# A change to a kernel

A Trainium2 kernel in raw Bass. Each change is traced through the code before it is run; then its result is given, and at the end why.

## The inputs

From the reference program:

~~~python
D_MODEL = 1024
BATCH = 1
SEQ = 256
DEPTH = 1
GDN_HEADS = 8
GDN_DK = 128
GDN_DV = 128
GDN_CONV = 4
GDN_CHUNK = 64
NSA_HEADS = 8
NSA_GROUPS = 2
NSA_DH = 128
CMP_BLOCK = 32
CMP_STRIDE = 16
CMP_HIDDEN = 256
SEL_BLOCK = 64
SEL_TOPN = 16
WINDOW = 512
NSA_Q_BLOCK = 32
FORCE_BONUS = 1000.0
REL_BUCKETS = 32
REL_MAX_DIST = 1024
FFN_HIDDEN = ((8 * D_MODEL + 3 * 256 - 1) // (3 * 256)) * 256
NORM_EPS = 1e-6
GDN_QK_W = GDN_HEADS * GDN_DK
GDN_V_W = GDN_HEADS * GDN_DV
NSA_W = NSA_HEADS * NSA_DH
NSA_KV_W = NSA_GROUPS * NSA_DH
IN_SPLITS = (GDN_QK_W, GDN_QK_W, GDN_V_W, GDN_V_W, GDN_HEADS, GDN_HEADS,
             NSA_W, 6 * NSA_KV_W, 3 * NSA_HEADS, 2 * D_MODEL)
IN_WIDTH = sum(IN_SPLITS)
kernel_name = "hybrid_gdn_nsa_gated_merge_swiglu"
_drawn_inputs = setup_inputs
def setup_inputs(seed: int = 0) -> dict:
    key = jax.random.key(seed)
    ks = jax.random.split(key, 21)
    L = DEPTH
    f32 = jnp.float32
    def nrm(k, shape, scale):
        return jax.random.normal(k, shape, f32) * scale
    dt = jnp.exp(jax.random.uniform(ks[5], (L, GDN_HEADS), f32, math.log(1e-3), math.log(1e-1)))
    return {
        "x": nrm(ks[0], (BATCH, SEQ, D_MODEL), 1.0),
        "norm1_w": 1.0 + nrm(ks[1], (L, D_MODEL), 0.02),
        "w_in": nrm(ks[2], (L, D_MODEL, IN_WIDTH), D_MODEL ** -0.5),
        "conv_w": nrm(ks[3], (L, GDN_CONV, 2 * GDN_QK_W + GDN_V_W), GDN_CONV ** -0.5),
        "a_log": jnp.log(jax.random.uniform(ks[4], (L, GDN_HEADS), f32, 1.0, 16.0)),
        "dt_bias": dt + jnp.log(-jnp.expm1(-dt)),
        "gdn_norm_w": 1.0 + nrm(ks[6], (L, GDN_DV), 0.02),
        "cmp_pe": nrm(ks[7], (L, 2, CMP_BLOCK, NSA_DH), 0.02),
        "cmp_w1": nrm(ks[8], (L, 2, CMP_BLOCK * NSA_DH, CMP_HIDDEN), (CMP_BLOCK * NSA_DH) ** -0.5),
        "cmp_w2": nrm(ks[9], (L, 2, CMP_HIDDEN, NSA_DH), CMP_HIDDEN ** -0.5),
        "q_norm_w": 1.0 + nrm(ks[10], (L, NSA_DH), 0.02),
        "k_norm_w": 1.0 + nrm(ks[11], (L, 3, NSA_DH), 0.02),
        "rel_bias": nrm(ks[12], (REL_BUCKETS, NSA_HEADS), 0.5),
        "w_proj_a": nrm(ks[13], (L, GDN_V_W, D_MODEL), GDN_V_W ** -0.5),
        "w_proj_b": nrm(ks[14], (L, NSA_W, D_MODEL), NSA_W ** -0.5),
        "w_out": nrm(ks[15], (L, D_MODEL, D_MODEL), D_MODEL ** -0.5),
        "norm2_w": 1.0 + nrm(ks[16], (L, D_MODEL), 0.02),
        "w_gate": nrm(ks[17], (L, D_MODEL, FFN_HIDDEN), D_MODEL ** -0.5),
        "w_up": nrm(ks[18], (L, D_MODEL, FFN_HIDDEN), D_MODEL ** -0.5),
        "w_down": nrm(ks[19], (L, FFN_HIDDEN, D_MODEL), FFN_HIDDEN ** -0.5),
    }
def setup_inputs(seed=0):
    import zlib
    import numpy as np
    out = dict(_drawn_inputs(seed))
    spreads = {}
    factors = {'norm1_w': 4.28,
     'gdn_norm_w': 8.0,
     'cmp_pe': 43.521,
     'q_norm_w': 8.0,
     'k_norm_w': 8.0,
     'norm2_w': 13.517,
     'rel_bias': 4.98}
    for name, (base, spread) in spreads.items():
        noise = np.random.default_rng([zlib.crc32(name.encode()), seed]).standard_normal(out[name].shape)
        drawn = base * np.exp(spread * noise) if base else spread * noise
        out[name] = jnp.asarray(drawn.astype(out[name].dtype))
    for name, factor in factors.items():
        out[name] = (out[name] * factor).astype(out[name].dtype)
    return out
~~~

## The kernel

This version passes the check below. Parts that the changes do not touch are left out, as marked.

~~~python
import math
from contextlib import ExitStack
import concourse.bass as bass
import numpy as np
from concourse import mybir
D_MODEL, SEQ = 1024, 256
HEADS, DH = 8, 128
GROUPS = 2
CMP_BLOCK, CMP_STRIDE, CMP_HIDDEN = 32, 16, 256
NCMP = SEQ // CMP_STRIDE - CMP_BLOCK // CMP_STRIDE + 1
CONV = 4
REL_BUCKETS, REL_MAX_DIST = 32, 1024
FFN = ((8 * D_MODEL + 3 * 256 - 1) // (3 * 256)) * 256
EPS = 1e-6
P = 128
TT = SEQ // P
KT = D_MODEL // P
CW = 256
# ... lines 19 to 28 left out
ROW_N1, ROW_N2, ROW_GDN, ROW_QN, ROW_KN, ROW_PE = 0, KT, 2 * KT, 2 * KT + 1, 2 * KT + 2, 2 * KT + 5
NROWS = ROW_PE + 2 * CMP_BLOCK
# ... lines 31 to 46 left out
CHUNKS = weight_chunks()
# ... lines 48 to 51 left out
UNSPLIT = ("cmpk", "cmpv")
# ... lines 53 to 56 left out
BANK_USE, COPY_NO, BANK_USER = {}, {}, []
# ... lines 58 to 66 left out
NRAW = 3
# ... lines 68 to 73 left out
SPLIT = [n for n, (k, _) in enumerate(CHUNKS) if k not in UNSPLIT]
# ... lines 75 to 84 left out
GRING = 3
# ... lines 86 to 133 left out
def hybrid_block(nc, x, norm1_w, w_in, conv_w, a_log, dt_bias, gdn_norm_w, cmp_pe, cmp_w1, cmp_w2,
# ... lines 135 to 139 left out
    with ctx:
# ... lines 141 to 152 left out
        NSPL = 2
        raw = [own(f"raw{i}", [P, KT, CW]) for i in range(NRAW)]
        w_hi = [own(f"w_hi{i}", [P, KT, CW], f32r) for i in range(NSPL)]
        w_lo = [own(f"w_lo{i}", [P, KT, CW], f32r) for i in range(NSPL)]
# ... lines 157 to 172 left out
        x_sb = ar(0, "x_sb", (P, TT, D_MODEL))
        xn_sb = ar(1, "xn_sb", (P, TT, D_MODEL))
# ... lines 175 to 223 left out
        ones = own("ones", [P, 4])
# ... lines 225 to 231 left out
        cols_b = own("cols_b", [P, NROWS])
# ... lines 233 to 244 left out
        warm = own("warm", [P, 1])
        scol = {n: own("s_" + n, [P, 8]) for n in ("c", "d", "x", "nm", "se", "fac")}
        xs = own("xs", [P, TT, 3])
        kcT = own("kcT", [P, GROUPS, 32])
        ps = [ctx.enter_context(nc.psum_tensor(f"ps{i}", [P, 512], f32)) for i in range(8)]
        stream_ps = ps[0:2]
        first_ps = [ps[0][:, 0:SEQ], ps[6][:, 0:SEQ]]
        gdn_ps, row_ps = ps[2:5], ps[2:6]
        log_ps, pt_ps, pv_ps = ps[5], ps[6], ps[7]
        def sem(name):
            return ctx.enter_context(nc.semaphore(name))
        raw_in = [sem(f"raw_in{i}") for i in range(NRAW + 1)]
        hi_done, lo_done = sem("hi_done"), sem("lo_done")
# ... lines 258 to 264 stand in the diff
        x_tile = [sem(f"x_tile{t}") for t in range(TT)]
        n1_in, bias_mm, bias_set = sem("n1_in"), sem("bias_mm"), sem("bias_set")
        vec_in, ident_in, const_in, levels_in, small_in, misc_in = sem("vec_in"), sem("ident_in"), sem("const_in"), sem("levels_in"), sem("small_in"), sem("misc_in")
        bias_out, bias_in = sem("bias_out"), sem("bias_in")
        csum_mm, csum_out, csum_tr = sem("csum_mm"), sem("csum_out"), sem("csum_tr")
        xres_in, out_done = sem("xres_in"), sem("out_done")
# ... lines 271 to 277 stand in the diff
        g_mm = sem("g_mm")
        g_out = [sem(f"g_out{i}") for i in range(GRING)]
        et_ready, kf_ready, ss_ready, on_ready = (sem(n) for n in (
            "et_ready", "kf_ready", "ss_ready", "on_ready"))
        o_scaled = sem("o_scaled")
# ... lines 283 to 304 left out
        def wait_lo(eng, s):
            if s == 0:
                eng.wait_ge(first_lo, 2)
                eng.wait_ge(second_lo, 1)
            else:
                eng.wait_ge(lo_done, s)
        def wait_bank(eng, n, t=0):
            kind, i = CHUNKS[n]
# ... lines 313 to 319 left out
            m, part = BANK_USER[BANK_USE[n] + t - 2]
            kind, i = CHUNKS[m]
            if kind in COPIED:
                eng.wait_ge(copied, COPY_NO[m] + part + 1)
            elif kind in ("mga", "mgb"):
                eng.wait_ge(mg_done, i + part + 1 + (4 if kind == "mgb" else 0))
            else:
                eng.wait_ge({"gz": zs_done, "pa": pa_done, "pb": pb_read, "wo": x1_done}[kind], i + part + 1)
# ... lines 328 to 330 left out
        def chunk_source(n):
            kind, i = CHUNKS[n]
            wide = lambda w, c: w.rearrange("(k p) n -> p k n", p=P)[:, :, c:c + CW]
            first = {"gk": GK, "gq": GQ, "gv": GV, "gz": GZ, "nq": NQ, "kc": NKV, "vc": NKV + KV_W, "ks": NKV + 2 * KV_W,
                     "vs": NKV + 3 * KV_W, "kw": NKV + 4 * KV_W, "vw": NKV + 5 * KV_W, "mga": MGATE, "mgb": MGATE + D_MODEL}
            if is_wide(n):
                w, c0 = (w_in[0], first[kind]) if kind in first else ({"pa": w_proj_a, "pb": w_proj_b, "wo": w_out}[kind][0], 0)
                c0 += i // 2 * 2 * CW
                k0 = i % 2 * KT // 2
                return [(None, w.rearrange("(k p) n -> p k n", p=P)[:, k0:k0 + KT // 2, c0:c0 + 2 * CW])]
            if kind in first:
                return [(slice(0, CW), wide(w_in[0], first[kind] + i * CW))]
            if kind in ("pa", "pb", "wo"):
                return [(slice(0, CW), wide({"pa": w_proj_a, "pb": w_proj_b, "wo": w_out}[kind][0], i * CW))]
            if kind in ("cmpk", "cmpv"):
                w = cmp_w1[0, 0 if kind == "cmpk" else 1].rearrange("(j p) n -> p j n", p=P)
                return [(slice(0, CW), w[:, i * KT:(i + 1) * KT, :])]
            if kind == "gu":
                return [(slice(0, P), w_gate[0].rearrange("(k p) n -> p k n", p=P)[:, :, i * P:(i + 1) * P]),
                        (slice(P, CW), w_up[0].rearrange("(k p) n -> p k n", p=P)[:, :, i * P:(i + 1) * P])]
            return [(None, w_down[0].rearrange("(k p) n -> p k n", p=P)[:, 2 * i:2 * i + 2, :])]
# ... lines 352 to 354 left out
        def loads_before(n):
            return sum(len(chunk_source(m)) for m in range(n + 1) if RAW_OF[m] == RAW_OF[n])
# ... lines 357 to 359 left out
        def level_columns(name):
            return {f"X{LEVELS - 1}": slice(0, P // 2), f"Z{LEVELS - 1}": slice(P // 2, P)}.get(name, slice(0, P))
        def level_tiles(l):
            s = P // 2
            if l < LEVELS - 1:
                return [(slice(s * d, s * d + s),) * 2 for d in range(P // s)]
            return [(slice(0, P // 2), slice(P // 2, P))]
        def problems(t, b):
            return t[:, 4 * b:4 * b + 4, :]
        def window(c, r, g):
            dst = flat[:].rearrange("p j (g n) -> p j g n", g=GROUPS)[:, 16 * r:16 * r + 16, g, 0:NCMP]
            src = cmp_raw[:, c, g, :].rearrange("p (n j) -> p j n", j=CMP_STRIDE)[:, :, r:r + NCMP]
            e = cols_b[:, ROW_PE + c * CMP_BLOCK + r * 16:ROW_PE + c * CMP_BLOCK + (r + 1) * 16]
            return dst, src, e.unsqueeze(2).to_broadcast([P, 16, NCMP])
        def pcol(name, b):
            return col[name][:, 2 * b:2 * b + 2, :].rearrange("p h t -> p (h t)")
        def wide_col(name, b):
            return pcol(name, b).unsqueeze(2).to_broadcast([P, 4, P])
        block = ctx.enter_context(nc.Block())
        @block.sync
        def _(sp):
# ... lines 381 to 386 stand in the diff
                    sp.wait_ge(csum_mm, 2)
                if m is not None:
                    if m in SPLIT_NO:
                        sp.wait_ge(hi_done, SPLIT_NO[m] + 1)
                        wait_lo(sp, SPLIT_NO[m])
                    else:
                        sp.wait_ge(half_done, 2 * m + 2)
                for where, src in chunk_source(n):
# ... lines 395 to 411 stand in the diff
                sp.dma_start(out[0].rearrange("(t p) d -> p t d", p=P)[:, t, c], out_sb[:, t, c]).then_inc(out_done, 16)
            sp.wait_ge(out_done, 16 * len(OUT_PIECES))
        @block.gpsimd
        def _(pool):
            nc.gpsimd.memset(ones[:], 1.0).then_inc(ones_set, 1)
# ... lines 417 to 426 left out
            pool.wait_ge(hi_done, 1)
            nc.gpsimd.tensor_tensor(w_lo[0][:, KT // 2:, :], raw[0][:, KT // 2:, :], w_hi[0][:, KT // 2:, :].bitcast(f32),
                                    ALU.subtract).then_inc(second_lo, 1)
            for k in range(8):
# ... lines 431 to 433 left out
                src = (kT if k < 4 else qT)[:, 4 * (k % 4):4 * (k % 4) + 4, :]
                nc.gpsimd.tensor_tensor(csq[k % 4][:].rearrange("p a (t c) -> p (a t) c", t=TT), src, src, ALU.mult).then_inc(conv_sq, 1)
# ... lines 436 to 442 left out
            for r in range(2):
                for g in range(GROUPS):
                    dst, src, e = window(0, r, g)
                    nc.gpsimd.tensor_tensor(dst, src, e, ALU.add).then_inc(flat_done, 1)
# ... lines 447 to 463 left out
            pool.wait_ge(hi_done, SPLIT_NO[AHEAD[-1]] + 1)
# ... lines 465 to 494 left out
        def _(act):
            count = [0]
            def link(ins):
                count[0] += 1
                ins.then_inc(act_step, 1)
                act.wait_ge(act_step, count[0])
            act.dma_start(rows_b[ROW_N1:ROW_N1 + KT, :], norm1_w[0].rearrange("(k p) -> k p", p=P)).then_inc(n1_in, 16)
            act.dma_start(rows_a[:], conv_w[0].rearrange("j (c p) -> (j c) p", p=P)).then_inc(vec_in, 16)
            act.dma_start(rows_b[ROW_N2:ROW_N2 + KT, :], norm2_w[0].rearrange("(k p) -> k p", p=P)).then_inc(vec_in, 16)
            act.dma_start(rows_b[ROW_GDN:ROW_GDN + 1, :], gdn_norm_w).then_inc(vec_in, 16)
# ... lines 505 to 512 stand in the diff
                if s >= NSPL:
# ... lines 514 to 535 stand in the diff
                act.wait_ge(small_in, 32)
                nc.scalar.activation(wsm_hi[:], wsm[:], ACT.Copy).then_inc(pre_act, 1)
            def small_out():
                act.wait_ge(pre_pe, 4)
                nc.scalar.activation(small_ch[:], ps[7][0:NSMALL, 0:SEQ], ACT.Copy).then_inc(small_raw, 1)
            def small_gates():
                act.wait_ge(cols_ready, 1)
                link(nc.scalar.activation(col["t0"][:], col["t0"][:], ACT.Exp))
                act.wait_ge(misc_in, 80)
                nc.scalar.activation(par[:, 0, :], par[:, 0, :], ACT.Exp)
                nc.scalar.activation(col["t0"][:], col["t0"][:], ACT.Ln, bias=ones[:, 0:1]).then_inc(pre_act, 1)
            def decay_factors():
                act.wait_ge(cols_ready, 2)
                nc.scalar.activation(col["eg"][:], col["gc"][:], ACT.Exp)
                nc.scalar.activation(col["kf"][:], col["gl"][:], ACT.Exp)
                nc.scalar.activation(col["beta"][:], small[:, :, HEADS:2 * HEADS].rearrange("p t h -> p h t"), ACT.Tanh, scale=0.5)
                nc.scalar.activation(gates[:], small[:, :, 2 * HEADS:], ACT.Tanh, scale=0.5).then_inc(pre_act, 1)
            def decays():
                for b in range(NB):
                    wait_use(act, "row", b)
                    nc.scalar.activation(problems(ET, b), problems(ET, b), ACT.Exp, scale=-1.0).then_inc(et_ready, 1)
            def evacuate(n, steps="ab"):
                kind, i = CHUNKS[n]
                if kind == "gu" and "a" in steps:
                    for half, (part, copied_one) in enumerate(((gsum, gside), (usum, uside))):
                        act.wait_ge(half_done, 2 * n + 1 + half)
                        if i >= 2:
                            act.wait_ge(gu_done, i - 1)
                        nc.scalar.activation(part[i % 2][:], gu_banks(i)[half][:, SEQ:], ACT.Copy).then_inc(copied_one, 1)
                    if i == 0:
                        act.wait_ge(rows_mm, 1)
                        nc.scalar.activation(rstd_rows[:], ps[6][:, 0:SEQ], ACT.Copy).then_inc(rows_out, 1)
# ... lines 568 to 578 left out
                act.wait_ge(half_done, 2 * n + 2)
                if kind in ("gk", "gq", "gv"):
# ... lines 581 to 588 left out
                    for a in range(2):
                        part = first_ps[a] if n == 0 else bank[:, a, :]
# ... lines 591 to 606 left out
            def evacuate_wide(n, t):
                kind, i = CHUNKS[n]
                j = i - 1 + t
                if kind == "nq":
# ... lines 611 to 616 left out
                    for q in range(4):
                        h = 2 * (i - 1) + q
                        nc.scalar.activation(sc[0][:, q // 2, q % 2 * P:(q % 2 + 1) * P], bank[:, q * P:(q + 1) * P], ACT.Square,
                                             accum_out=col["rn"][:, h, t:t + 1]).then_inc(nq_sq, 1)
# ... lines 621 to 674 left out
            def gdn(name, blocks):
                if name == "row":
                    return
                for b in blocks:
                    u = stage_use(name, b)
                    bank, done = gdn_ps[u % GRING], g_out[u % GRING]
# ... lines 681 to 690 left out
                    elif name == "v1":
                        act.wait_ge(g_mm, u + 1)
                        link(nc.scalar.activation(problems(AXb, b)[:, 1:4:2, :], b4[:, 0:2, :], ACT.Copy))
                        for hh in range(2):
                            h = 2 * b + hh
                            ins = nc.scalar.activation(problems(Db, b)[:, 2 * hh + 1, :], b4[:, 2 + hh, :], ACT.Copy,
                                                       scale=col["gl"][:, h, 1:2])
# ... lines 698 to 704 left out
            def misc(m):
                if m in (TURN_KS, TURN_KW):
# ... lines 707 to 709 left out
                    nc.scalar.activation(dst, log_ps[:].rearrange("p (t g c) -> p t g c", t=TT, g=GROUPS), ACT.Copy,
                                         scale=wk[:, 1 + j:2 + j]).then_inc(m_out, 1)
                elif m == TURN_KC:
                    act.wait_ge(m_pe, m + 1)
                    act.wait_ge(ones_set, 3)
                    nc.scalar.activation(kcT[:, :, 0:NCMP], log_ps[:, 0:32].rearrange("p (g c) -> p g c", g=GROUPS)[:, :, 0:NCMP],
                                         ACT.Copy, scale=wk[:, 0:1]).then_inc(m_out, 1)
# ... lines 717 to 726 left out
                elif m == LOGITS_C:
                    act.wait_ge(m_pe, m + 1)
                    nc.scalar.activation(sc[0][:].rearrange("p a c -> p (a c)"), log_ps[:], ACT.Copy).then_inc(m_out, 1)
                elif m == TURN_PC:
                    act.wait_ge(m_pe, m + 1)
                    nc.scalar.activation(pcT[:], log_ps[:].rearrange("p (a c) -> p a c", a=2 * TT), ACT.Copy).then_inc(m_out, 1)
            def hidden(c):
                act.wait_ge(hid_mm, c + 1)
                nc.scalar.activation(hid[:, c, :, :].rearrange("p a m -> p (a m)"), ps[6][:, CW:CW + 64], ACT.Tanh, scale=0.5).then_inc(hid_th, 1)
            def unit(i):
                if i < len(UNITS):
# ... lines 738 to 740 left out
                    for a in range(2):
                        nc.scalar.activation(sc[i % 3][:, a, 0:w], sc[i % 3][:, a, 0:w], ACT.Exp,
                                             bias=scol["nm"][:, 2 * (i % 3) + a:2 * (i % 3) + a + 1],
                                             accum_out=scol["se"][:, 2 * (i % 3) + a:2 * (i % 3) + a + 1]).then_inc(e_done, 1)
                if 2 <= i < len(UNITS) + 2:
# ... lines 746 to 751 left out
                    nc.scalar.activation(pt[j % 2][:, 0:nb, :], pt_ps[:].rearrange("p (a c) -> p a c", a=4)[:, 0:nb, :], ACT.Copy).then_inc(t_out, 1)
                if i >= 3:
# ... lines 754 to 756 left out
                    nc.scalar.activation(nqT[:, h, t * P:(t + 1) * P], pv_ps[:, 0:P], ACT.Copy).then_inc(v_out, 1)
            def second_norm(i):
                act.wait_ge(tr_ready, 4 + i + 1)
                for k in (2 * i, 2 * i + 1):
                    nc.scalar.activation(h_hi[:, k, :], ps[2 + k // 2][:, (k % 2) * SEQ:(k % 2 + 1) * SEQ], ACT.Copy,
                                         scale=cols_b[:, ROW_N2 + k:ROW_N2 + k + 1]).then_inc(h_hi_done, 1)
# ... lines 763 to 771 stand in the diff
                        evacuate(n - 1, "a" if n in GU_OPENING else "ab")
                    if CHUNKS[n - 1] in LAST_OF_KIND:
                        evacuate_late(n - 1)
                    if n + 1 < len(CHUNKS) and n not in LATE_IN_SLOT:
                        for m in slot_splits(n):
# ... lines 777 to 781 left out
                    if CHUNKS[n - 1] not in LAST_OF_KIND:
# ... lines 783 to 797 left out
                if n in (6, 10):
                    act.wait_ge(csum_mm, 1 if n == 6 else 2)
                    nc.scalar.activation(csum[:], ps[5][:], ACT.Copy).then_inc(csum_out, 1)
                for half in range(2):
# ... lines 802 to 810 left out
                    if n - 1 in (AT["cmpk", 3], AT["cmpv", 3]) and half == 0:
                        act.wait_ge(half_done, 2 * n)
                        nc.scalar.activation(hid_tok[:], ps[6][:, 0:CW], ACT.Copy).then_inc(hid_raw, 1)
# ... lines 814 to 819 left out
                    if (n, half) == SOFTMAX_C:
                        act.wait_ge(pc_s, 1)
                        nc.scalar.activation(pc[:], pc[:], ACT.Exp).then_inc(pc_e, 1)
                    for b in SPLIT_YA.get((n, half), []):
                        u = stage_use("ot", b)
                        act.wait_ge(g_mm, u + 1)
                        nc.scalar.activation(ya_hi[:, 2 * b:2 * b + 2, :].rearrange("p k c -> p (k c)"), gdn_ps[u % GRING][:], ACT.Copy,
                                             scale=zw[:]).then_inc(ya_hi_done, 1)
# ... lines 828 to 834 left out
                if n == AT["mgb", 0]:
                    act.wait_ge(v_out, len(UNITS))
                    for b in range(NB):
                        nc.scalar.activation(yb_hi[:, 2 * b:2 * b + 2, :], nqT[:, 2 * b:2 * b + 2, :], ACT.Copy).then_inc(yb_hi_done, 1)
        @block.vector
        def _(dve):
            count = [0]
            def link(ins):
# ... lines 843 to 850 stand in the diff
                dve.wait_ge(hi_done, s + 1)
                nc.vector.tensor_tensor(w_lo[s % NSPL][:], raw[RAW_OF[n]][:], w_hi[s % NSPL][:].bitcast(f32),
                                        ALU.subtract).then_inc(lo_done, 1)
            def rsqrt(y, xx, u, done=None):
                link(nc.vector.tensor_scalar(u.bitcast(i32), xx.bitcast(i32), 1, None, ALU.logical_shift_right))
                link(nc.vector.tensor_scalar(y.bitcast(i32), u.bitcast(i32), -1, 0x5F1FFFF9, ALU.mult, ALU.add))
                link(nc.vector.tensor_tensor(u, y, y, ALU.mult))
                link(nc.vector.scalar_tensor_tensor(u, u, -1.0, xx, ALU.mult, ALU.mult))
                link(nc.vector.scalar_tensor_tensor(y, u, RSQ_B, y, ALU.add, ALU.mult))
                link(nc.vector.tensor_tensor(u, y, y, ALU.mult))
                link(nc.vector.scalar_tensor_tensor(u, u, RSQ_A ** 2, xx, ALU.mult, ALU.mult))
                link(nc.vector.scalar_tensor_tensor(u, u, -10.0 / 3.0, u, ALU.add, ALU.mult))
                last = nc.vector.scalar_tensor_tensor(y, u, 5.0, y, ALU.add, ALU.mult)
                if done is None:
                    link(last)
                else:
                    last.then_inc(done, 1)
            def radicand(dst, sums, scale, eps, after=1.0):
                return nc.vector.tensor_scalar(dst, sums, scale * RSQ_C / after ** 2, eps * RSQ_C / after ** 2, ALU.mult, ALU.add)
            def h_low(before, row, tiles=range(KT)):
                for k in tiles:
                    dve.wait_ge(h_hi_done, before + 2 * (k // 2) + 2)
                    nc.vector.scalar_tensor_tensor(h_lo[:, k, :], ps[2 + k // 2][:, (k % 2) * SEQ:(k % 2 + 1) * SEQ],
                                                   cols_b[:, row + k:row + k + 1], h_hi[:, k, :].bitcast(f32),
                                                   ALU.mult, ALU.subtract).then_inc(h_lo_done, 1)
# ... lines 876 to 910 stand in the diff
            def small_split():
                dve.wait_ge(pre_act, 1)
                nc.vector.tensor_tensor(wsm_lo[:], wsm[:], wsm_hi[:].bitcast(f32), ALU.subtract).then_inc(pre_dve, 1)
            def small_columns():
# ... lines 915 to 918 left out
                link(nc.vector.tensor_tensor(col["t1"][:], a, par[:, 1, :].unsqueeze(2).to_broadcast([P, HEADS, TT]), ALU.add))
# ... lines 920 to 922 left out
            def small_gates():
                dve.wait_ge(pre_act, 2)
                link(nc.vector.tensor_tensor(col["t1"][:], col["t1"][:], col["t0"][:], ALU.add))
                nc.vector.scalar_tensor_tensor(col["g"][:], col["t1"][:], -1.0, par[:, 0, :].unsqueeze(2).to_broadcast([P, HEADS, TT]), ALU.mult, ALU.mult).then_inc(pre_dve, 1)
            def decay_factors():
                dve.wait_ge(pre_pe, 5)
# ... lines 929 to 931 left out
                nc.vector.tensor_tensor(col["gl"][:].rearrange("p h t -> p (h t)"), ps[7][:, 400:416],
                                        col["gc"][:].rearrange("p h t -> p (h t)"), ALU.subtract).then_inc(cols_ready, 1)
            def stage_columns():
                dve.wait_ge(pre_act, 3)
                link(nc.vector.tensor_scalar(col["beta"][:], col["beta"][:], 0.5, 0.5, ALU.mult, ALU.add))
# ... lines 937 to 939 left out
                link(nc.vector.tensor_scalar(gates[:], gates[:], 0.5, 0.5, ALU.mult, ALU.add))
            def conv(k):
                dve.wait_ge(copied, k + 1)
                step = [0, 0]
                for j in range(CONV - 1):
                    for a in range(2):
                        acc, src = cacc[k % 2][:, a, :], cin[k % 2]
# ... lines 947 to 959 left out
            def gdn(name, blocks):
                for b in blocks:
                    u = stage_use(name, b)
                    bank, done = gdn_ps[u % GRING], g_out[u % GRING]
# ... lines 964 to 1047 left out
            def flatten():
                dve.wait_ge(copied, COPY_NO[AT["vc", 0]] + 1)
                dve.wait_ge(half_done, 2 * AT["cmpk", 3] + 2)
                for r in range(2):
                    for g in range(GROUPS):
                        dst, src, e = window(1, r, g)
# ... lines 1054 to 1059 left out
            def misc(m):
                if m == W2_K:
                    dve.wait_ge(m_pe, m + 1)
                    link(nc.vector.tensor_copy(kc[:].rearrange("p g d -> p (g d)"), log_ps[0:NCMP, 0:GROUPS * DH]))
                    for g in range(GROUPS):
                        link(nc.vector.tensor_tensor_reduce(sc[0][0:NCMP, 0, 0:DH], kc[:, g, :], kc[:, g, :], 1.0, 0.0, ALU.mult, ALU.add,
                                                            accum_out=scol["d"][0:NCMP, g:g + 1]))
# ... lines 1067 to 1187 left out
            for n in range(len(CHUNKS) + 1):
# ... lines 1189 to 1236 left out
                for half in range(2):
# ... lines 1238 to 1268 left out
                    for b in SPLIT_YA.get((n, half), []):
                        dve.wait_ge(ya_hi_done, b + 1)
                        nc.vector.scalar_tensor_tensor(ya_lo[:, 2 * b:2 * b + 2, :].rearrange("p k c -> p (k c)"), gdn_ps[stage_use("ot", b) % GRING][:], zw[:],
                                                       ya_hi[:, 2 * b:2 * b + 2, :].rearrange("p k c -> p (k c)").bitcast(f32),
                                                       ALU.mult, ALU.subtract).then_inc(ya_lo_done, 1)
# ... lines 1274 to 1283 left out
                if n == AT["mgb", 0]:
                    for b in range(NB):
                        dve.wait_ge(yb_hi_done, b + 1)
                        nc.vector.tensor_tensor(yb_lo[:, 2 * b:2 * b + 2, :], nqT[:, 2 * b:2 * b + 2, :], yb_hi[:, 2 * b:2 * b + 2, :].bitcast(f32), ALU.subtract).then_inc(yb_lo_done, 1)
            for i, (t, c) in enumerate(OUT_PIECES):
                if i < 3:
                    dve.wait_ge(dn_last, i + 1)
                else:
                    dve.wait_ge(half_done, 2 * len(CHUNKS))
                bank = ps[4 + 2 * t + c.start // 512][:, c.start % 512:(c.stop - 1) % 512 + 1]
                nc.vector.scalar_tensor_tensor(out_sb[:, t, c], bank, scol["x"][:, 4 + t:5 + t], x1[:, t, c], ALU.mult, ALU.add).then_inc(fin, 1)
        @block.tensor
        def _(pe):
            def three(pairs, bank, lhs, rhs, start, stop):
                (lh, ll), (rh, rl) = pairs
                pe.matmul(bank, lhs(lh), rhs(rh), start=start, stop=False)
                pe.matmul(bank, lhs(lh), rhs(rl), start=False, stop=False)
# ... lines 1301 to 1342 stand in the diff
                    pe.matmul(ps[7][:, 400 + t:416:2], ones_sq[:], col["g"][:, :, t], start=True, stop=True)
                for b in range(NB):
                    last = pe.matmul(ps[7][32 * b:32 * b + 4, 0:P], pcol("g", b), upper[:], start=True, stop=True)
                last.then_inc(pre_pe, 1)
            def half_chunk(n, half):
                kind, i = CHUNKS[n]
# ... lines 1349 to 1357 stand in the diff
                else:
                    pe.wait_ge(raw_in[RAW_OF[n]], 16 * loads_before(n))
                acts, split = (h_hi, h_lo), None
                if kind == "pa":
                    acts, split = (ya_hi, ya_lo), (ya_hi_done, ya_lo_done)
                if kind == "pb":
                    acts, split = (yb_hi, yb_lo), (yb_hi_done, yb_lo_done)
                if kind == "wo":
                    acts, split = (mix_hi, mix_lo), (mix_hi_done, mix_lo_done)
                if kind in ("cmpk", "cmpv"):
# ... lines 1368 to 1374 left out
                    for j in range(KT):
                        g = 32 * (j % 4)
                        last = pe.matmul(ps[6][g:g + 32, 0:CW], flat[:, i * KT + j, :], raw[RAW_OF[n]][:, j, :],
                                         start=(i == 0 and j < 4), stop=(i == 3 and j >= 4))
                        if j == KT // 2 - 1:
                            last.then_inc(half_done, 1)
# ... lines 1381 to 1393 left out
                elif kind == "gu":
# ... lines 1395 to 1409 left out
                    elif half == 0:
                        row_tiles(0, range(KT - 2))
                        pe.wait_ge(x1_done, 4)
                        to_channels(x1, (KT - 2, KT - 1), tr_ready)
# ... lines 1414 to 1417 left out
                elif is_wide(n):
# ... lines 1419 to 1422 left out
                    for j in range(KT // 2):
                        k = i % 2 * KT // 2 + j
                        if split and i < 2 and half == 0 and k % 2 == 0:
                            for parts in split:
                                pe.wait_ge(parts, k // 2 + 1)
                        last = three((acts, w4), bank, lambda a: a[:, k, half * P:(half + 1) * P], lambda a: a[:, j, :],
                                     k == 0, k == KT - 1)
                else:
                    bank = stream_ps[BANK_USE[n] % 2][:, half * SEQ:(half + 1) * SEQ]
                    if n == 0:
                        if half == 1:
                            return None
                        both = [(o, slice(a * P, (a + 1) * P)) for a, o in enumerate(first_ps)]
                        for k in range(KT):
                            if k < KT // 2:
                                pe.wait_ge(first_hi, k // 2 + 1)
                            else:
                                pe.wait_ge(hi_done, 1)
                            pe.wait_ge(h_hi_done, k + 1)
                            for o, c in both:
                                pe.matmul(o, hi[:, k, c], h_hi[:, k, :], start=(k == 0), stop=False)
                            if k < KT // 2:
                                pe.wait_ge(first_lo, k // 2 + 1)
                                for o, c in both:
                                    pe.matmul(o, lo[:, k, c], h_hi[:, k, :], start=False, stop=False)
# ... lines 1448 to 1454 stand in the diff
                            for k in range(KT // 2, KT):
# ... lines 1456 to 1469 stand in the diff
                        if kind in TOKEN_MAJOR:
                            last = three((acts, (hi, lo)), bank, lambda a: a[:, k, half * P:(half + 1) * P], lambda a: a[:, k, :],
                                         k == 0, k == KT - 1)
                        else:
                            last = three(((hi, lo), acts), bank, lambda a: a[:, k, half * P:(half + 1) * P], lambda a: a[:, k, :],
# ... lines 1475 to 1492 left out
            def decay_rows():
                pe.wait_ge(rows_cum, NB)
                pe.wait_ge(sel_done, 1)
                for q in range(4):
                    for b in range(NB):
                        group = slice(32 * b, 32 * b + 4)
# ... lines 1499 to 1502 left out
            def gdn(name, blocks):
# ... lines 1504 to 1506 left out
                for b in blocks:
# ... lines 1508 to 1520 left out
                    elif name == "knT" or name[0] == "T":
                        if name[0] == "T":
                            src, before = Db, f"Y{name[1:]}"
                        else:
                            src, before = AXb, "kt"
# ... lines 1526 to 1602 left out
            def misc(m):
# ... lines 1604 to 1633 left out
                elif m in (TURN_LC, TURN_PC):
                    for b in range(2 * TT):
                        src = sc[0][:].rearrange("p a c -> p (a c)")[:, b * P:(b + 1) * P] if m == TURN_LC else pc[:, b].rearrange("p c n -> p (c n)")
# ... lines 1637 to 1756 left out
~~~

## The check

Each version is built for the chip and then run in the instruction-level simulator with its race detector on. The run must end, and the outputs must be finite and agree with the reference within bounds. A version can fail by a data race, a semaphore race, a deadlock, NaN or inf, wrong values, a read of memory that it has not written, or a refusal by the build. The simulator fills memory that was never written with NaN and refuses most reads of bytes that still belong to an earlier tile.

## Change 1, to the kernel above

~~~diff
--- before.py
+++ after.py
@@ -258,7 +258,9 @@
         first_hi, first_lo, second_lo = sem("first_hi"), sem("first_lo"), sem("second_lo")
         early_hi, early_lo, cols_set = sem("early_hi"), sem("early_lo"), sem("cols_set")
         raw_first = sem("raw_first")
-        rstd_ready = sem("rstd_ready")
+        root_in, rstd_ready = sem("root_in"), sem("rstd_ready")
+        roots = sem("roots")
+        raw_early = [sem(f"raw_early{i}") for i in range(2)]
         rows_cum, sel_done, et_masked = sem("rows_cum"), sem("sel_done"), sem("et_masked")
         half_done = sem("half_done")
         copied = sem("copied")
@@ -271,7 +273,7 @@
         ones_set, relb_set, d_init = sem("ones_set"), sem("relb_set"), sem("d_init")
         dve_step, act_step = sem("dve_step"), sem("act_step")
         pre_pe, pre_dve, pre_act = sem("pre_pe"), sem("pre_dve"), sem("pre_act")
-        xss, xn_done, xn_late = sem("xss"), sem("xn_done"), sem("xn_late")
+        xss, xn_done, n1_cols = sem("xss"), sem("xn_done"), sem("n1_cols")
         tr_ready, h_hi_done, h_lo_done = sem("tr_ready"), sem("h_hi_done"), sem("h_lo_done")
         conv_acc, conv_done, conv_sq = (sem(n) for n in ("conv_acc", "conv_done", "conv_sq"))
         cols_ready, rk_ready, rq_ready, rn_ready = sem("cols_ready"), sem("rk_ready"), sem("rq_ready"), sem("rn_ready")
@@ -381,6 +383,9 @@
             for t in range(TT):
                 sp.dma_start(x_sb[:, t, :], x[0, t * P:(t + 1) * P, :]).then_inc(x_tile[t], 16)
             sp.dma_start(ident[:], c_ident).then_inc(ident_in, 16)
+            def load_halves(n):
+                for k, landed in ((slice(0, KT // 2), raw_early[n - 1]), (slice(KT // 2, KT), raw_in[n])):
+                    sp.dma_start(raw[n][:, k, :], chunk_source(n)[0][1][:, k, :]).then_inc(landed, 16)
             def load_chunk(n):
                 m = RAW_BEFORE[n]
                 if m is None and n in AHEAD:
@@ -395,17 +400,17 @@
                     r = raw[RAW_OF[n]]
                     dst = r[:, :, where] if where is not None else r[:].rearrange("p k c -> p (k c)").rearrange("p (k c) -> p k c", k=src.shape[1])
                     sp.dma_start(dst, src).then_inc(raw_in[RAW_OF[n]], 16)
-            for k, landed in ((slice(0, KT // 2), raw_first), (slice(KT // 2, KT), raw_in[0])):
+            for k, landed in ((slice(0, 2), raw_first), (slice(2, KT // 2), raw_first), (slice(KT // 2, KT), raw_in[0])):
                 sp.dma_start(raw[0][:, k, :], chunk_source(0)[0][1][:, k, :]).then_inc(landed, 16)
-            sp.wait_ge(n1_in, 16)
-            sp.wait_ge(vec_in, 96)
-            load_chunk(1)
+            sp.wait_ge(x_tile[1], 16)
+            load_halves(1)
+            load_halves(2)
             sp.dma_start(upper[:], c_upper).then_inc(const_in, 16)
-            load_chunk(2)
+            load_chunk(3)
             wi = w_in[0].rearrange("(k p) n -> p k n", p=P)
             sp.dma_start(wsm[:, :, 0:2 * HEADS], wi[:, :, GA:GA + 2 * HEADS]).then_inc(small_in, 16)
             sp.dma_start(wsm[:, :, 2 * HEADS:], wi[:, :, NGATE:NGATE + 3 * HEADS]).then_inc(small_in, 16)
-            for n in range(3, len(CHUNKS)):
+            for n in range(4, len(CHUNKS)):
                 load_chunk(n)
             for i, (t, c) in enumerate(OUT_PIECES):
                 sp.wait_ge(fin, i + 1)
@@ -505,8 +510,18 @@
             act.dma_start(rows_b[ROW_QN:ROW_QN + 1, :], q_norm_w).then_inc(vec_in, 16)
             act.dma_start(rows_b[ROW_KN:ROW_KN + 3, :], k_norm_w[0]).then_inc(vec_in, 16)
             act.dma_start(rows_b[ROW_PE:NROWS, :], cmp_pe[0].rearrange("c j d -> (c j) d")).then_inc(vec_in, 16)
+            def split_hi_halves(n):
+                act.wait_ge(raw_early[n - 1], 16)
+                if n >= NSPL:
+                    act.wait_ge(half_done, 2 * SPLIT[n - NSPL] + 2)
+                nc.scalar.activation(w_hi[n % NSPL][:, 0:KT // 2, :], raw[n][:, 0:KT // 2, :], ACT.Copy).then_inc(early_hi, 1)
+                act.wait_ge(raw_in[n], 16)
+                nc.scalar.activation(w_hi[n % NSPL][:, KT // 2:, :], raw[n][:, KT // 2:, :], ACT.Copy).then_inc(hi_done, 1)
             def split_hi(n):
                 if n not in SPLIT_NO:
+                    return
+                if n == 2:
+                    split_hi_halves(n)
                     return
                 s = SPLIT_NO[n]
                 act.wait_ge(raw_in[RAW_OF[n]], 16 * loads_before(n))
@@ -514,22 +529,27 @@
                     act.wait_ge(half_done, 2 * SPLIT[s - NSPL] + 2)
                 nc.scalar.activation(w_hi[s % NSPL][:], raw[RAW_OF[n]][:], ACT.Copy).then_inc(hi_done, 1)
             act.wait_ge(ones_set, 1)
-            nc.scalar.activation(warm[:], ones[:, 0:1], ACT.Exp)
+            nc.scalar.activation(warm[:], ones[:, 0:1], ACT.Sqrt)
+            act.wait_ge(root_in, 1)
+            nc.scalar.activation(scol["x"][:, 4:5], scol["x"][:, 0:1], ACT.Sqrt).then_inc(roots, 1)
             act.wait_ge(x_tile[1], 16)
-            nc.scalar.activation(xn_sb[:, 1, 512:], x_sb[:, 1, 512:], ACT.Square, accum_out=scol["c"][:, 2:3]).then_inc(xss, 1)
-            act.wait_ge(rstd_ready, 1)
-            nc.scalar.activation(xn_sb[:, 1, 0:512], x_sb[:, 1, 0:512], ACT.Copy, scale=scol["x"][:, 5:6]).then_inc(xn_done, 1)
+            nc.scalar.activation(xn_sb[:, 1, :], x_sb[:, 1, :], ACT.Square, accum_out=scol["c"][:, 2:3]).then_inc(xss, 1)
+            act.wait_ge(root_in, 2)
+            nc.scalar.activation(scol["x"][:, 5:6], scol["x"][:, 1:2], ACT.Sqrt).then_inc(roots, 1)
+            act.wait_ge(pre_pe, 1)
+            nc.scalar.activation(cols_b[:, ROW_N1:ROW_N1 + KT], ps[7][:, P + ROW_N1:P + ROW_N1 + KT], ACT.Copy).then_inc(n1_cols, 1)
             act.wait_ge(raw_first, 16)
             nc.scalar.activation(w_hi[0][:, 0:2, :], raw[0][:, 0:2, :], ACT.Copy).then_inc(first_hi, 1)
             for k in range(KT):
                 if k == 2:
+                    act.wait_ge(raw_first, 32)
                     nc.scalar.activation(w_hi[0][:, 2:KT // 2, :], raw[0][:, 2:KT // 2, :], ACT.Copy).then_inc(first_hi, 1)
                 if k == 4:
                     act.wait_ge(raw_in[0], 16)
                     nc.scalar.activation(w_hi[0][:, KT // 2:, :], raw[0][:, KT // 2:, :], ACT.Copy).then_inc(hi_done, 1)
                 act.wait_ge(tr_ready, k // 2 + 1)
                 if k == 0:
-                    act.wait_ge(pre_dve, 2)
+                    act.wait_ge(n1_cols, 1)
                 nc.scalar.activation(h_hi[:, k, :], ps[2 + k // 2][:, (k % 2) * SEQ:(k % 2 + 1) * SEQ], ACT.Copy,
                                      scale=cols_b[:, ROW_N1 + k:ROW_N1 + k + 1]).then_inc(h_hi_done, 1)
             def small_split():
@@ -763,9 +783,7 @@
             for n in range(len(CHUNKS) + 1):
                 kind, i = CHUNKS[n] if n < len(CHUNKS) else (None, 0)
                 if n == 0:
-                    act.wait_ge(raw_in[1], 16)
-                    for k, done in ((slice(0, KT // 2), early_hi), (slice(KT // 2, KT), hi_done)):
-                        nc.scalar.activation(w_hi[1][:, k, :], raw[1][:, k, :], ACT.Copy).then_inc(done, 1)
+                    split_hi_halves(1)
                 else:
                     conv_phase = n <= FIRST_STAGE_SLOT
                     if not conv_phase and n != AT["gu", 1]:
@@ -843,8 +861,16 @@
                 count[0] += 1
                 ins.then_inc(dve_step, 1)
                 dve.wait_ge(dve_step, count[0])
+            def split_lo_halves(n):
+                for k, split, parts, done in ((slice(0, KT // 2), early_hi, n, early_lo), (slice(KT // 2, KT), hi_done, n + 1, lo_done)):
+                    dve.wait_ge(split, parts)
+                    nc.vector.tensor_tensor(w_lo[n % NSPL][:, k, :], raw[n][:, k, :], w_hi[n % NSPL][:, k, :].bitcast(f32),
+                                            ALU.subtract).then_inc(done, 1)
             def split_lo(n):
                 if n not in SPLIT_NO:
+                    return
+                if n == 2:
+                    split_lo_halves(n)
                     return
                 s = SPLIT_NO[n]
                 dve.wait_ge(raw_in[RAW_OF[n]], 16 * loads_before(n))
@@ -876,35 +902,43 @@
             nc.vector.memset(cin[0][:, :, 0:3], 0.0)
             nc.vector.memset(cin[1][:, :, 0:3], 0.0).then_inc(pre_dve, 1)
             dve.wait_ge(x_tile[0], 16)
-            link(nc.vector.tensor_tensor_reduce(xn_sb[:, 0, :], x_sb[:, 0, :], x_sb[:, 0, :], 1.0, 0.0, ALU.mult, ALU.add,
-                                                accum_out=scol["x"][:, 0:1]))
-            dve.wait_ge(x_tile[1], 16)
-            nc.vector.tensor_tensor_reduce(xn_sb[:, 1, 0:512], x_sb[:, 1, 0:512], x_sb[:, 1, 0:512], 1.0, 0.0, ALU.mult, ALU.add,
+            nc.vector.tensor_tensor_reduce(xn_sb[:, 0, :], x_sb[:, 0, :], x_sb[:, 0, :], 1.0, 0.0, ALU.mult, ALU.add,
                                            accum_out=scol["c"][:, 1:2]).then_inc(xss, 1)
+            dve.wait_ge(xss, 1)
+            def mean_square(t):
+                nc.vector.tensor_scalar(scol["x"][:, t:t + 1], scol["c"][:, t + 1:t + 2], 1.0 / D_MODEL, EPS,
+                                        ALU.mult, ALU.add).then_inc(root_in, 1)
+            def one_over_root(t):
+                square, root, part = (scol["x"][:, c + t:c + t + 1] for c in (0, 4, 6))
+                y = scol["x"][:, 2 + t:3 + t]
+                dve.wait_ge(roots, t + 1)
+                link(nc.vector.reciprocal(y, root))
+                link(nc.vector.scalar_tensor_tensor(part, square, y, y, ALU.mult, ALU.mult))
+                link(nc.vector.scalar_tensor_tensor(part, part, -10.0 / 3.0, part, ALU.add, ALU.mult))
+                nc.vector.scalar_tensor_tensor(y, part, 5.0, y, ALU.add, ALU.mult).then_inc(rstd_ready, 1)
+            def scale_x(t, c):
+                dve.wait_ge(rstd_ready, t + 1)
+                nc.vector.tensor_scalar(xn_sb[:, t, 512 * c:512 * c + 512], x_sb[:, t, 512 * c:512 * c + 512],
+                                        scol["x"][:, 2 + t:3 + t], 3.0 / 8.0, ALU.mult, ALU.mult).then_inc(xn_done, 1)
+            mean_square(0)
+            one_over_root(0)
+            scale_x(0, 0)
             dve.wait_ge(xss, TT)
-            link(nc.vector.tensor_tensor(scol["x"][:, 1:2], scol["c"][:, 1:2], scol["c"][:, 2:3], ALU.add))
-            link(radicand(scol["x"][:, 2:4], scol["x"][:, 0:2], 1.0 / D_MODEL, EPS))
-            rsqrt(scol["x"][:, 4:6], scol["x"][:, 2:4], scol["x"][:, 6:8], rstd_ready)
-            dve.wait_ge(rstd_ready, 1)
-            nc.vector.tensor_scalar(xn_sb[:, 0, :], x_sb[:, 0, :], scol["x"][:, 4:5], None, ALU.mult).then_inc(xn_done, 1)
-            dve.wait_ge(pre_pe, 1)
-            nc.vector.tensor_copy(cols_b[:, ROW_N1:ROW_N1 + KT], ps[7][:, P + ROW_N1:P + ROW_N1 + KT]).then_inc(pre_dve, 1)
-            nc.vector.tensor_scalar(xn_sb[:, 1, 512:], x_sb[:, 1, 512:], scol["x"][:, 5:6], None, ALU.mult).then_inc(xn_late, 1)
-            dve.wait_ge(pre_dve, 2)
+            mean_square(1)
+            scale_x(0, 1)
+            one_over_root(1)
+            scale_x(1, 0)
+            scale_x(1, 1)
+            dve.wait_ge(n1_cols, 1)
             for q in range(2):
                 dve.wait_ge(first_hi, q + 1)
                 nc.vector.tensor_tensor(w_lo[0][:, 2 * q:2 * q + 2, :], raw[0][:, 2 * q:2 * q + 2, :], w_hi[0][:, 2 * q:2 * q + 2, :].bitcast(f32),
                                         ALU.subtract).then_inc(first_lo, 1)
                 h_low(0, ROW_N1, (2 * q, 2 * q + 1))
             h_low(0, ROW_N1, range(KT // 2, KT))
+            split_lo_halves(1)
             dve.wait_ge(pre_pe, 3)
             link(nc.vector.tensor_copy(cols_b[:, ROW_N2:], ps[7][:, P + ROW_N2:P + NROWS]))
-            for k, split, done in ((slice(0, KT // 2), early_hi, early_lo), (slice(KT // 2, KT), None, lo_done)):
-                if split is not None:
-                    dve.wait_ge(split, 1)
-                else:
-                    dve.wait_ge(hi_done, 2)
-                nc.vector.tensor_tensor(w_lo[1][:, k, :], raw[1][:, k, :], w_hi[1][:, k, :].bitcast(f32), ALU.subtract).then_inc(done, 1)
             nc.vector.tensor_copy(cols_a[:], ps[7][:, 0:CONV * 24]).then_inc(cols_set, 1)
             link(nc.vector.tensor_scalar(wk[:], cols_b[:, ROW_KN:ROW_KN + 3], cols_b[:, ROW_QN:ROW_QN + 1], DH ** -0.5, ALU.mult, ALU.mult))
             link(nc.vector.tensor_scalar(zw[:], cols_b[:, ROW_GDN:ROW_GDN + 1], 0.5, None, ALU.mult))
@@ -1301,42 +1335,42 @@
                 return pe.matmul(bank, lhs(ll), rhs(rh), start=False, stop=stop)
             def transpose(o, i, n=P):
                 return pe.transpose(o, i, ident[0:n, 0:n])
-            def to_channels(src, tiles, turned):
+            def to_channels(src, tiles, turned, tokens=range(TT)):
                 for k in tiles:
-                    for t in range(TT):
+                    for t in tokens:
                         o = (k % 2) * SEQ + t * P
                         last = transpose(ps[2 + k // 2][:, o:o + P], src[:, t, k * P:(k + 1) * P])
-                    if k % 2:
+                    if k % 2 and turned is not None:
                         last.then_inc(turned, 1)
             def keep_busy(times):
                 for _ in range(times):
                     pe.matmul(ps[0][:, 0:P], ones_sq[:], ones_sq[:], start=True, stop=True)
             pe.wait_ge(ones_set, 2)
-            keep_busy(30)
+            keep_busy(14)
             pe.wait_ge(ident_in, 16)
             pe.wait_ge(n1_in, 16)
             transpose(ps[7][:, P + ROW_N1:P + ROW_N1 + KT], rows_b[ROW_N1:ROW_N1 + KT, :], KT).then_inc(pre_pe, 1)
-            keep_busy(6)
-            pe.wait_ge(xn_done, TT)
-            to_channels(xn_sb, range(KT // 2), tr_ready)
-            pe.wait_ge(xn_late, 1)
-            to_channels(xn_sb, range(KT // 2, KT), tr_ready)
+            keep_busy(3)
+            for t in range(TT):
+                for c in range(2):
+                    pe.wait_ge(xn_done, 2 * t + c + 1)
+                    to_channels(xn_sb, range(c * KT // 2, (c + 1) * KT // 2), tr_ready if t == TT - 1 else None, (t,))
             def row_columns():
-                pe.wait_ge(pre_dve, 2)
+                pe.wait_ge(n1_cols, 1)
                 pe.wait_ge(vec_in, 96)
                 transpose(ps[7][:, 0:CONV * 24], rows_a[:], CONV * 24).then_inc(pre_pe, 1)
                 transpose(ps[7][:, P:P + NROWS], rows_b[:], NROWS).then_inc(pre_pe, 1)
             def small_columns():
                 pe.wait_ge(pre_act, 1)
                 pe.wait_ge(cols_set, 1)
-                pe.wait_ge(pre_dve, 3)
+                pe.wait_ge(pre_dve, 2)
                 for k in range(KT):
                     last = three(((wsm_hi, wsm_lo), (h_hi, h_lo)), ps[7][0:NSMALL, 0:SEQ],
                                  lambda a: a[:, k, :], lambda a: a[:, k, :], k == 0, k == KT - 1)
                 last.then_inc(pre_pe, 1)
             def decay_columns():
                 pe.wait_ge(const_in, 16)
-                pe.wait_ge(pre_dve, 4)
+                pe.wait_ge(pre_dve, 3)
                 pe.wait_ge(ones_set, 2)
                 for t in range(TT):
                     pe.matmul(ps[7][:, 384 + t:400:2], upper[:], col["g"][:, :, t], start=True, stop=True)
@@ -1349,9 +1383,10 @@
                 if n in SPLIT_NO:
                     s = SPLIT_NO[n]
                     hi, lo = w_hi[s % NSPL], w_lo[s % NSPL]
-                    if half == 0 and n > 1:
+                    if half == 0 and n > 2:
                         pe.wait_ge(hi_done, s + 1)
                         wait_lo(pe, s)
+                    if half == 0 and n > 1:
                         wait_bank(pe, n)
                 elif half != cmp_half(n):
                     return None
@@ -1448,7 +1483,7 @@
                             pe.wait_ge(h_lo_done, k + 1)
                             for o, c in both:
                                 pe.matmul(o, hi[:, k, c], h_lo[:, k, :], start=False, stop=False)
-                            if k == 2:
+                            if k == KT - 1:
                                 row_columns()
                         pe.wait_ge(second_lo, 1)
                         for o, c in both:
@@ -1456,14 +1491,14 @@
                                 last = pe.matmul(o, lo[:, k, c], h_hi[:, k, :], start=False, stop=(k == KT - 1))
                             last.then_inc(half_done, 1)
                         return None
-                    if n == 1 and half == 0:
+                    if n in (1, 2) and half == 0:
                         for k in range(KT):
                             if k == 0:
-                                pe.wait_ge(early_hi, 1)
-                                pe.wait_ge(early_lo, 1)
+                                pe.wait_ge(early_hi, n)
+                                pe.wait_ge(early_lo, n)
                             if k == KT // 2:
-                                pe.wait_ge(hi_done, 2)
-                                wait_lo(pe, 1)
+                                pe.wait_ge(hi_done, n + 1)
+                                wait_lo(pe, n)
                             last = three(((hi, lo), acts), bank, lambda a: a[:, k, 0:P], lambda a: a[:, k, :], k == 0, k == KT - 1)
                         return last
                     for k in range(KT):
~~~

### Trace

1. Hunks, in order.
- Semaphores: adds `root_in`, `roots`, `raw_early[0..1]` and `n1_cols`; drops `xn_late`.
- SP: adds `load_halves`. Chunk 0's first half becomes two DMAs, both incrementing `raw_first`. Chunks 1 and 2 load by halves, and the `n1_in`/`vec_in` waits leave SP.
- ACT: `split_hi_halves`, two Sqrt, a full-row Square of tile 1, the ROW_N1 copy from `ps[7]`, and a second `raw_first` wait at 32.
- ACT slot 0: `split_hi_halves(1)`.
- DVE: `split_lo_halves`, and the norm chain on `scol["x"]` columns 0 to 7.
- PE: `to_channels` takes tokens, `xn_done` counts to 4, `row_columns` moves to k = 7, the `pre_dve` waits drop by one, and n = 2 joins the halved path.

2. `xss`: can DVE's `dve.wait_ge(xss, 1)` be met by ACT's increment in place of its own? ACT's Square follows `act.wait_ge(root_in, 1)`, and `root_in` first rises in `mean_square(0)`, after that wait. Only the DVE reduction can supply the first increment. ACT then gives 2, which `dve.wait_ge(xss, TT)` needs before reading `scol["c"][:, 2:3]`.

3. Columns of `scol["x"]`. For t = 0: square is column 0, y 2, root 4, part 6. For t = 1: 1, 3, 5, 7. ACT writes column 4 after `root_in` 1 and column 5 after `root_in` 2. DVE reads each after `roots` 1 and 2. The dependent DVE steps on `y` and `part` pass through `link` or `rstd_ready`, an order which the Trainium skill's VectorE page makes necessary for a same-engine read after write. Is the square safe to reread on DVE? `roots >= t + 1` implies that `root_in` had already reported that write.

4. Arithmetic: with y close to 1/root, part = square·y² is about 1. Then (1 − 10/3)·1 = −7/3, and (−7/3 + 5)·y = 8/3·y. `scale_x` multiplies by y and by `3.0 / 8.0`, which restores y. The values agree, and the refinement absorbs the Sqrt table's error.

5. DVE lost `dve.wait_ge(x_tile[1], 16)`. Who orders its reads of `x_sb[:, 1, :]`? `scale_x(1, ·)` follows `roots` 2, which follows ACT's Square, itself behind `act.wait_ge(x_tile[1], 16)`. The same chain orders Square's scratch write of `xn_sb[:, 1, :]` before DVE overwrites it.

6. `xn_done`: DVE issues (0,0), (0,1), (1,0), (1,1), counts 1 to 4. PE waits for 2t + c + 1 = 1, 2, 3, 4. `turned` is None for t = 0. For t = 1, tiles 1, 3, 5 and 7 increment `tr_ready`, four times as ACT expects. The t = 0 transposes into the same bank precede on PE, whose matmuls complete in program order according to the TensorE page. Banks 2 and 3 are finished when ACT reads them, while PE writes 4 and 5.

7. `ps[7]`: ACT reads ROW_N1 after `pre_pe` 1. PE's next printed write there is in `row_columns`, behind `pe.wait_ge(n1_cols, 1)`. DVE waits for `pre_pe` 3 only after `split_lo_halves(1)`. Could that circle back to the moved `row_columns`? The split needs `early_hi` 1 and `hi_done` 2. ACT gives both from loads alone, since n = 1 is below NSPL. `row_columns` at k = 7 needs `h_lo_done` 8, issued by DVE before the split. No cycle.

8. `pre_dve`: now 1 for the cin memset, 2 for `small_split`, 3 for `small_gates`. PE's waits of 2 and 3 match. Further users in unprinted lines cannot be checked.

9. Chunk 2: ACT waits `half_done` 2·0 + 2 = 2 before overwriting `w_hi[0]`; chunk 0 supplies exactly two. `early_hi` becomes 2 and `hi_done` 3. DVE waits for 2 and 3, `early_lo` becomes 2 and `lo_done` 2. PE waits `early_hi` 2, `early_lo` 2, `hi_done` 3, and `wait_lo(pe, 2)` becomes `lo_done` 2. GpSimd's old write of `w_lo[0]` is behind `second_lo`, which PE passed before `half_done` 2. The counts hold. `raw_early[0]` and `raw_early[1]` each take one DMA, as do the first uses of `raw_in[1]` and `raw_in[2]`.

10. `raw_first`: the SP loop is now `for k, landed in ((slice(0, 2), raw_first), (slice(2, KT // 2), raw_first), ...)`. Each DMA ends in `.then_inc(landed, 16)`, and nothing stands between them, so both are in flight together. The consumer is `act.wait_ge(raw_first, 16)` followed by `w_hi[0][:, 0:2, :]` from `raw[0][:, 0:2, :]`. Does a value of 16 mean that the first DMA landed?

The DMA page says no. A DMA's 16 is the sum of separate +1s from engines that finish independently, and with two DMAs on one semaphore the later one's early completions can fill the count. A concrete schedule: engines 0 to 7 post for both DMAs, giving 16, while engines 8 to 15 have posted for neither. Partitions 64 to 127 of `raw[0][:, 0:2, :]` may then still be unwritten when ACT reads them.

11. Does anything else order that read? ACT's earlier waits concern `ones_set`, `root_in`, `x_tile[1]` and `pre_pe`; none follows from the first raw DMA. Issue order on the SP queue gives no completion order either. The later `act.wait_ge(raw_first, 32)` is sound, since 32 is both DMAs in full, but it comes after the first split has been issued. DVE's `w_lo[0][:, 0:2, :]` reads the same raw bytes behind `first_hi` 1 and inherits the gap.

12. Before the change, one DMA covered `slice(0, KT // 2)`, so 16 was its full count. The neighbouring code waits either on a one-DMA semaphore (`x_tile[t]`, `raw_early`) or on the total (`vec_in` 96, `small_in` 32). Only `raw_first` has an intermediate wait with two unordered increments.

13. Weighing: the norm chain, the transposes, the moved `row_columns` and the halved chunk 2 close on printed lines. The open fault is the wait at 16 on `raw_first`, which increments of either DMA can meet. It is present in the structure on every run, even where the first DMA happens to land in time, and it comes near the kernel's start. The stale read of `raw[0]` is its consequence. A semaphore race is the forecast, with a data race on the same bytes the nearest alternative.

Verdict before the run: it fails with a semaphore race (chance of passing: 13 in 100).

### Result

The version failed with a semaphore race.

~~~text
SemaphoreRace: Activation (I-623) waits for semaphore $112 raw_first >= 16, which can be met by SP (I-180) (incremented it to 16) and also by SP (I-181) (incremented it to 32): on hardware the wait may pass after either.
~~~

## Trying a fix

Steps 10 to 12 found this: I-180 and I-181 are the two SP loads of `raw[0]`, both counting on `raw_first`, so Activation's I-623 wait at 16 can be met by either. The second load needs its own semaphore; merging the loads would undo the change's split.

~~~diff
--- before.py
+++ after.py
@@ -258,5 +258,5 @@
         first_hi, first_lo, second_lo = sem("first_hi"), sem("first_lo"), sem("second_lo")
         early_hi, early_lo, cols_set = sem("early_hi"), sem("early_lo"), sem("cols_set")
-        raw_first = sem("raw_first")
+        raw_first, raw_second = sem("raw_first"), sem("raw_second")
         root_in, rstd_ready = sem("root_in"), sem("rstd_ready")
         roots = sem("roots")
@@ -401,5 +401,5 @@
                     dst = r[:, :, where] if where is not None else r[:].rearrange("p k c -> p (k c)").rearrange("p (k c) -> p k c", k=src.shape[1])
                     sp.dma_start(dst, src).then_inc(raw_in[RAW_OF[n]], 16)
-            for k, landed in ((slice(0, 2), raw_first), (slice(2, KT // 2), raw_first), (slice(KT // 2, KT), raw_in[0])):
+            for k, landed in ((slice(0, 2), raw_first), (slice(2, KT // 2), raw_second), (slice(KT // 2, KT), raw_in[0])):
                 sp.dma_start(raw[0][:, k, :], chunk_source(0)[0][1][:, k, :]).then_inc(landed, 16)
             sp.wait_ge(x_tile[1], 16)
@@ -543,5 +543,5 @@
             for k in range(KT):
                 if k == 2:
-                    act.wait_ge(raw_first, 32)
+                    act.wait_ge(raw_second, 16)
                     nc.scalar.activation(w_hi[0][:, 2:KT // 2, :], raw[0][:, 2:KT // 2, :], ACT.Copy).then_inc(first_hi, 1)
                 if k == 4:
~~~

Each of the two semaphores now takes one DMA, so 16 is its full count and each Copy reads only bytes that its wait covers. DVE inherits the order through `first_hi`. One more semaphore is used. The remaining risk is a fault in the left-out lines, or a second one in the norm chain or the halved chunks, hidden by this stop; the printed counts there close. Chance of passing: 82 in 100.

The patched version passed the check.

The run confirms that the patched version passes the check; it was not run on a chip. The patch cures the fault and gives up nothing: both loads and the copy between their waits stay. Waiting for 32 before the first Copy would also close it, at the cost of that overlap.

## Why change 1 failed

The deciding rule is in the Trainium skill's DMA page: a DMA's 16 is the sum of independent +1s, so two DMAs in flight on one semaphore can fill a count of 16 between them. Before the change one DMA covered `slice(0, KT // 2)`, and 16 was its full count.

A chip would be exposed too: the page reports stale partitions on trn2 in this pattern. This kernel's stale read was not run.

The trace in hindsight. Step 10 decided it, and step 12 rightly set the waits on totals apart. The page's two-DMA warning supports the eight-plus-eight schedule, though no run shows it. The patched version keeps the norm chain, the transposes, the moved `row_columns` and the halved chunk 2, so its pass settles the doubts of steps 2 to 9 for the check only. In step 7, "from loads alone" is too strong: ACT reaches `split_hi_halves(1)` only after its norm work and its `h_hi` copies, which wait for `root_in`, `pre_pe` 1, `tr_ready` and `n1_cols`. None of these needs `row_columns`, so the finding of no cycle stands. Step 8 left open further users of `pre_dve` in left-out lines; the pass shows no fault there. The data race named as the nearest alternative in step 13 would be a consequence of the same wait.

To carry over. When DMAs share a semaphore, as after one is split in two, check every wait below the total: an intermediate multiple of 16 does not say that any one DMA has fully landed, unless each DMA that the wait does not count is issued only after that wait or after the counted DMAs have completed.
